# A change to a kernel

A Trainium2 kernel in raw Bass. Each change is traced through the code before it is run; then its result is given, and at the end why.

## The inputs

From the reference program:

~~~python
D_MODEL = 1024
BATCH = 1
SEQ = 256
DEPTH = 2
HEAD_DIM = 64
A_HEADS = D_MODEL // (4 * HEAD_DIM)
A_VDIM = 2 * HEAD_DIM
B_HEADS = D_MODEL // (2 * HEAD_DIM)
C_HEADS = D_MODEL // HEAD_DIM
Q_BLOCK = 128
N_GROUPS = 4
EXPERTS_PER_GROUP = 4
N_EXPERTS = N_GROUPS * EXPERTS_PER_GROUP
TOP_K = 2
D_EXPERT = D_MODEL
MOE_BLOCK = 128
EPS = 1e-6
N_EVEN = (DEPTH + 1) // 2
N_ODD = DEPTH // 2
kernel_name = 'hybrid_diff_stickbreak_fox_hmoe'
_drawn_inputs = setup_inputs
def setup_inputs(seed: int = 0) -> dict:
    key = jax.random.key(seed)
    ks = iter(jax.random.split(key, 32))
    nrm = lambda shape, scale: jax.random.normal(next(ks), shape, jnp.float32) * scale
    gain = lambda shape: 1.0 + nrm(shape, 0.02)
    d = D_MODEL
    return {
        'x': nrm((BATCH, SEQ, d), 1.0),
        'norm_mix_g': gain((DEPTH, d)),
        'norm_ffn_g': gain((DEPTH, d)),
        'ab_w_in': nrm((N_EVEN, d, 3 * d), d ** -0.5),
        'a_q_gain': gain((N_EVEN, HEAD_DIM)),
        'a_k_gain': gain((N_EVEN, HEAD_DIM)),
        'a_lam_q1': nrm((N_EVEN, HEAD_DIM), 0.1),
        'a_lam_k1': nrm((N_EVEN, HEAD_DIM), 0.1),
        'a_lam_q2': nrm((N_EVEN, HEAD_DIM), 0.1),
        'a_lam_k2': nrm((N_EVEN, HEAD_DIM), 0.1),
        'a_subln_g': gain((N_EVEN, A_VDIM)),
        'ab_w_out': nrm((N_EVEN, d, d), d ** -0.5),
        'c_w_in': nrm((N_ODD, d, 3 * d + C_HEADS), d ** -0.5),
        'c_b_f': jax.random.uniform(next(ks), (N_ODD, C_HEADS), jnp.float32, 2.0, 5.0),
        'c_q_gain': gain((N_ODD, HEAD_DIM)),
        'c_k_gain': gain((N_ODD, HEAD_DIM)),
        'c_w_out': nrm((N_ODD, d, d), d ** -0.5),
        'moe_w_group': nrm((DEPTH, d, N_GROUPS), d ** -0.5),
        'moe_b_group': nrm((DEPTH, N_GROUPS), 0.01),
        'moe_w_router': nrm((DEPTH, d, N_EXPERTS), d ** -0.5),
        'moe_b_router': nrm((DEPTH, N_EXPERTS), 0.01),
        'moe_w_gate': nrm((DEPTH, N_EXPERTS, d, D_EXPERT), d ** -0.5),
        'moe_w_up': nrm((DEPTH, N_EXPERTS, d, D_EXPERT), d ** -0.5),
        'moe_w_down': nrm((DEPTH, N_EXPERTS, D_EXPERT, d), D_EXPERT ** -0.5),
    }
def setup_inputs(seed=0):
    import zlib
    import numpy as np
    out = dict(_drawn_inputs(seed))
    spreads = {}
    factors = {'a_lam_k2': 3.506,
     'c_q_gain': 8.0,
     'c_k_gain': 5.213,
     'moe_b_group': 4.358,
     'moe_b_router': 5.781}
    for name, (base, spread) in spreads.items():
        noise = np.random.default_rng([zlib.crc32(name.encode()), seed]).standard_normal(out[name].shape)
        drawn = base * np.exp(spread * noise) if base else spread * noise
        out[name] = __import__('jax').numpy.asarray(drawn.astype(out[name].dtype))
    for name, factor in factors.items():
        out[name] = (out[name] * factor).astype(out[name].dtype)
    return out
~~~

## The kernel

This version passes the check below. Parts that the changes do not touch are left out, as marked.

~~~python
import math
from contextlib import ExitStack
import concourse.bass as bass
from concourse import mybir
F32 = mybir.dt.float32
F32R = mybir.dt.float32r
BF16 = mybir.dt.bfloat16
I32 = mybir.dt.int32
ALU = mybir.AluOpType
ACT = mybir.ActivationFunctionType
AX_X = mybir.AxisListType.X
P = 128
D = 1024
T = 256
NT = T // P
NC = D // P
HALF = D // 2
SUB = NC // 2
COLS = 512
UNITS = 6
UNIT = SUB * D
HD = 64
A_HEADS, B_HEADS, C_HEADS = 4, 8, 16
JOBS = 8
N_GROUPS, PER_GROUP = 4, 4
N_EXPERTS = N_GROUPS * PER_GROUP
NR = N_GROUPS + N_EXPERTS
RING = 8
SPARE = RING
QUAD = 4
QUAD_UNITS = QUAD * UNITS
PLACES = [(SPARE, 0) if i == RING else ((i - (i > RING)) % RING, (i - (i > RING)) // RING)
          for i in range(QUAD_UNITS)]
USES = [sum(1 for s, _ in PLACES if s == slot) for slot in range(RING + 1)]
SLOTS = 64
ROUNDS = T // SLOTS
EPS = 1e-6
NEG = -1e30
SW = 3 * P
LAYERS = 2
LAM_INIT = 0.8 - 0.6 * math.exp(-0.3 * 0)
STEPS = 2 * UNITS
SCALE = HD ** -0.5
ROOTS_EVEN = 5
EVEN_UNITS = [("norm", 0), ("norm", 4), ("v", 0), ("scaled", 8), ("plain", 12), ("v", HALF)]
ODD_UNITS = [("norm", 0), ("norm", 4), ("norm", 8), ("norm", 12), ("v", 0), ("v", HALF)]
PLAN = [EVEN_UNITS, ODD_UNITS]
class LayerSignals:
    def __init__(self, nc, ctx, layer, shared):
        def sem(name):
            return ctx.enter_context(nc.semaphore(f"{name}_{layer}"))
# ... lines 52 to 56 left out
        self.out_psum = shared["out_psum"]
        self.x_mixed = shared["x_mixed"]
        self.ht_psum = shared["ht_psum"]
        self.ht_ready = shared["ht_ready"]
# ... lines 61 to 69 left out
        self.exp_done = sem("exp_done")
# ... lines 71 to 106 left out
def trunk(nc, x, norm_mix_g, norm_ffn_g, ab_w_in, a_q_gain, a_k_gain, a_lam_q1, a_lam_k1, a_lam_q2,
          a_lam_k2, a_subln_g, ab_w_out, c_w_in, c_b_f, c_q_gain, c_k_gain, c_w_out, moe_w_group,
          moe_b_group, moe_w_router, moe_b_router, moe_w_gate, moe_w_up, moe_w_down, out):
    with ExitStack() as ctx:
        def sb(name, shape, dt=F32):
            return ctx.enter_context(nc.sbuf_tensor(name, shape, dt))
        def sem(name):
            return ctx.enter_context(nc.semaphore(name))
        def rounded(name, shape, at):
            return nc.alloc_sbuf_tensor_at(name, shape, F32R, offset=at)
# ... lines 117 to 120 left out
        x_sb = sb("x_sb", [P, NT, D])
        hn = sb("hn", [P, NT, D])
        oT = hn[:, :, :].rearrange("p a (b t) -> p (a b) t", t=T)
# ... lines 124 to 144 left out
        ident = sb("ident", [P, P])
# ... lines 146 to 160 left out
        earlier = sb("earlier", [P, PER_GROUP, PER_GROUP])
        gain_mix = sb("gain_mix", [P, LAYERS, NC])
        gain_ffn = sb("gain_ffn", [P, LAYERS, NC])
# ... lines 164 to 197 left out
        last_quads = sb("last_quads", [P, LAYERS], I32)
        qk_flat = qkT[:, :, :].rearrange("p a b -> p (a b)")
        xT = qk_flat[:, 0:512].rearrange("p (s h t) -> p s h t", s=SUB, h=2)
        take = rounded("take", [P, NT, 3 * SLOTS], attention_at + 4 * (NT * D + 512))
        giveT = [qk_flat[:, 1024 + T * i:1024 + T * (i + 1)] for i in range(2)]
        give = qk_flat[:, 768:1024].rearrange("p (t s) -> p t s", t=NT)
        gathered_sb = qk_flat[:, 1536:2048]
        sig = qk_flat[:, 2048:2560]
        hid = qk_flat[:, 2560:3072]
        hidT = qk_flat[:, 3072:3584].rearrange("p (s t) -> p s t", s=SUB)
        y_sb = qk_flat[:, 3584:4096]
        bank = [ctx.enter_context(nc.psum_tensor(f"bank{i}", [P, COLS], F32)) for i in range(8)]
        ACC, GATE, UP, Y, MISC = bank[0:4], bank[4], bank[5], bank[6], bank[7]
        O_BANK, SUM_BANK = bank[6], bank[7]
        pool_step = sem("pool_step")
        consts_made = sem("consts_made")
        act_step = sem("act_step")
        dve_step = sem("dve_step")
        x_loaded = sem("x_loaded")
        gains_loaded = sem("gains_loaded")
        params_loaded = sem("params_loaded")
        router_loaded = sem("router_loaded")
        forget_loaded = sem("forget_loaded")
        forget_zeroed = sem("forget_zeroed")
# ... lines 222 to 232 left out
        squares_summed = sem("squares_summed")
# ... lines 234 to 245 left out
        CONSTS = 20
        GAINS, PARAMS = 16 * 8, 16 * 13
        ROUTER, FORGET, WIN = 16 * 12, 16 * 9, 16 * 2
# ... lines 249 to 251 left out
        SUBLN = 4
        def is_b(layer, job):
            return layer == 0 and job >= A_HEADS
        def score_banks(layer, j):
            first = (2, 4, 0)[(j - A_HEADS) % 3] if is_b(layer, j) else 2 + 2 * (j % 2)
            return bank[first:first + 2]
        def rows(w):
            return w.rearrange("(h p s) n -> h p s n", h=2, s=SUB)
        def whole(layer, u):
            return layer == 0 and u == 0
        def split(layer, u):
            return u if layer == 0 else UNITS - 1 + u + 1
        def win_view(u):
            return ring[u][:, :].rearrange("p (c n) -> p c n", c=NC)
        def wout_view(h):
            return ring[UNITS + h][:, :].rearrange("p (c n) -> p c n", n=D)
        def expert_rhs(u, s, half):
            return ring[u][:, s * D + HALF * half:s * D + HALF * (half + 1)]
        def maps_before(layer, job):
            return job + max(0, job - A_HEADS) if layer == 0 else 2 * job
        def roots_before(layer, which):
            names = ("mix", "qk") + (("sub",) if layer == 0 else ()) + ("ffn0", "ffn1")
            return names.index(which) + 1 + ROOTS_EVEN * layer
        def place(k, u):
            return PLACES[UNITS * k + u]
        def turns(quad, k):
            return quad * QUAD + k
        def used(s, quad, k, u):
            slot, lap = place(k, u)
            return s.unit_used[slot], quad * USES[slot] + (lap + 1)
        def spread_by(layer, j):
            groups, first = norm_steps[layer], max(norm_steps[layer] + 2, STEPS - norm_steps[layer])
            return max(0, -(-groups * (j - first + 1) // (STEPS - first)))
        def spread(column, shape):
            return column.to_broadcast(shape)
        def by_chunk(normed, t, h, s):
            return normed[:, t, HALF * h:HALF * (h + 1)].rearrange("p (q s) -> p s q", s=SUB)[:, s, :]
        def gains(table, layer, h, n):
            g = table[:, layer, SUB * h:SUB * (h + 1)]
            return g.rearrange("p (c a) -> p c a", a=1).to_broadcast([P, SUB, n])
        def map_cols(i):
            return slice(0, P) if i == 0 else slice(P, SW)
        block = ctx.enter_context(nc.Block())
        @block.sync
        def _(sp):
            for t in range(NT):
                sp.dma_start(x_sb[:, t, :], x[0, t * P:(t + 1) * P, :]).then_inc(x_loaded, 16)
            def load(dst, src, signal):
                sp.dma_start(dst, src).then_inc(signal, 16)
            def load_win(layer, u):
                for h in range(2):
                    sp.dma_start(win_view(u)[:, SUB * h:SUB * (h + 1), :],
                                 rows(w_in[layer])[h, :, :, COLS * u:COLS * (u + 1)]
                                 ).then_inc(layers[layer].unit_loaded[u], 16)
            def load_wout(layer):
                for h in range(2):
                    sp.dma_start(wout_view(h), w_out[layer].rearrange("(h c p) n -> h p c n", h=2,
                                                                      p=P)[h]
                                 ).then_inc(wout_loaded, 16)
            def load_unit(layer, slot, u, e):
                w = (moe_w_gate, moe_w_up, moe_w_down)[u // 2][layer]
                src = w[bass.ds(e, 1)].rearrange("e (h p s) n -> (e h) p (s n)", h=2, s=SUB)[u % 2]
                sp.dma_start(ring[slot][:, :], src).then_inc(layers[layer].unit_loaded[slot], 16)
# ... lines 315 to 343 left out
            for layer in range(LAYERS):
# ... lines 345 to 348 left out
                load_wout(layer)
                sp.wait_ge(s.out_psum, 4 * layer + 4)
                for slot in range(UNITS, RING):
                    load_unit(layer, slot, slot - UNITS, 1)
# ... lines 353 to 378 left out
            for q in range(4):
                sp.wait_ge(layers[-1].moe_out, q + 1)
                t, h = q // 2, q % 2
                sp.dma_start(out[0, t * P:(t + 1) * P, HALF * h:HALF * (h + 1)],
                             x_sb[:, t, HALF * h:HALF * (h + 1)]).then_inc(out_stored, 16)
            sp.wait_ge(out_stored, 64)
        @block.gpsimd
        def _(pool):
            steps = [0]
            def own(ins):
                steps[0] += 1
                ins.then_inc(pool_step, 1)
                pool.wait_ge(pool_step, steps[0])
            made_before = [0]
            def made(ins):
                made_before[0] += 1
                ins.then_inc(consts_made, 1)
                pool.wait_ge(consts_made, made_before[0])
            def select(out_ap, in_ap, pattern, cmp, base, mult, fill):
                return pool.affine_select(out=out_ap, in_=in_ap, pattern=pattern, compare_op=cmp,
                                          fill=fill, base=base, channel_multiplier=mult)
            own(pool.memset(ident[:, :], 0.0))
            made(select(ident[:, :], ident[:, :], [[-1, P]], ALU.not_equal, 0, 1, 1.0))
            own(pool.memset(ident_bf[:, :], 0.0))
            made(select(ident_bf[:, :], ident_bf[:, :], [[-1, P]], ALU.not_equal, 0, 1, 1.0))
            own(pool.memset(slide[:, :], 0.0))
            for g in range(3):
                made(pool.memset(slide[0:HD, 30 + 32 * g:31 + 32 * g], 1.0))
                made(pool.memset(slide[HD:P, 31 + 32 * g:32 + 32 * g], 1.0))
            own(pool.memset(slide_all[:, :], 0.0))
            made(pool.memset(slide_all[:, 31:32], 1.0))
            made(pool.iota(dist[:, 0:P], [[-1, P]], base=0, channel_multiplier=1,
                      allow_small_or_imprecise_dtypes=True))
            made(pool.iota(dist[:, P:SW], [[-1, T]], base=P, channel_multiplier=1,
                      allow_small_or_imprecise_dtypes=True))
            own(pool.memset(mask_causal[:, :], 0.0))
            made(select(mask_causal[:, 0:P], mask_causal[:, 0:P], [[-1, P]], ALU.is_ge, 0, 1, NEG))
            made(select(mask_causal[:, 2 * P:SW], mask_causal[:, 2 * P:SW], [[-1, P]], ALU.is_ge, 0, 1,
                   NEG))
            own(pool.memset(mask_strict[:, :], 0.0))
            made(select(mask_strict[:, 0:P], mask_strict[:, 0:P], [[1, P]], ALU.is_gt, 0, -1, NEG))
            made(select(mask_strict[:, 2 * P:SW], mask_strict[:, 2 * P:SW], [[1, P]], ALU.is_gt, 0, -1,
                   NEG))
            own(pool.memset(neg_ones[:, :], -1.0))
            made(select(neg_from[:, :], neg_ones[:, :], [[-1, P]], ALU.is_ge, 0, 1, 0.0))
            own(pool.memset(ones_bf[:, :], 1.0))
            made(select(before_bf[:, :], ones_bf[:, :], [[1, P]], ALU.is_gt, 0, -1, 0.0))
            made(select(strict[:, :], ones_bf[:, :], [[1, P]], ALU.is_gt, 0, -1, 0.0))
            made(pool.iota(slot_id[:, :, :], [[0, 2], [1, SLOTS]], base=0, channel_multiplier=0,
                      allow_small_or_imprecise_dtypes=True))
            own(pool.memset(sel_head[:, :], 0.0))
            for g in range(3):
                part = sel_head[32 * g:32 * (g + 1), :]
                last = select(part, part, [[-1, 32]], ALU.not_equal, 0, 1, 1.0)
                own(last)
            made(pool.iota(desc4[:, :], [[-1, 4]], base=4, channel_multiplier=0,
                      allow_small_or_imprecise_dtypes=True))
        @block.scalar
        def _(act):
            act.preload_act_table_set("natural_log_exp_and_others")
            steps = [0]
            def own(ins):
                steps[0] += 1
                ins.then_inc(act_step, 1)
                act.wait_ge(act_step, steps[0])
            def sum_squares(s, t):
                act.activation(qk_flat[:, D * t:D * (t + 1)], x_sb[:, t, :], ACT.Square,
                               accum_out=ssq[:, t:t + 1]).then_inc(squares_summed, 1)
            def weights_high(s, u):
                act.wait_ge(s.unit_loaded[u], WIN)
                if u >= 2:
                    act.wait_ge(s.proj_psum, 2 * (u - 1))
                for h in range(2):
                    part = slice(SUB * h, SUB * (h + 1))
                    act.activation(w_high[u % 2][:, part, :], win_view(u)[:, part, :],
                                   ACT.Copy).then_inc(s.w_high, 1)
            def root_guess(s, n, r, c0, c1, scale=1.0):
                act.wait_ge(s.rsq_in, n)
                own(act.activation(root_ln[0:r, c0:c1], root_x[0:r, c0:c1], ACT.Ln, scale=scale))
                act.activation(root_y[0:r, c0:c1], root_ln[0:r, c0:c1], ACT.Exp, scale=-0.5
                               ).then_inc(s.rsq_guess, 1)
            def slots_free(layer, j):
                s = layers[layer]
                if j >= 2 and is_b(layer, j - 2):
                    act.wait_ge(s.o_psum, j - 1)
                elif j >= 2:
                    act.wait_ge(s.t_psum, maps_before(layer, j - 1))
            def exponentials(layer, j):
# ... lines 467 to 481 left out
                for m in range(2):
# ... lines 483 to 487 left out
                    for i in range(NT):
                        k = 2 * m + i
                        last = act.activation(probs[:, slot, map_cols(i)], b[:, map_cols(i)], ACT.Exp,
                                              bias=nmax[:, j % 2, k:k + 1],
                                              accum_out=rsum[:, j % 2, k:k + 1])
                    last.then_inc(s.exp_done, 1)
            def second(layer, j):
                s = layers[layer]
                if is_b(layer, j):
                    slots_free(layer, j)
                    for m in range(2):
                        slot = 2 * (j % 2) + m
                        act.wait_ge(s.t_psum, maps_before(layer, j) + m + 1)
                        act.activation(probs[:, slot, :], score_banks(layer, j)[m][:, 0:SW], ACT.Exp
                                       ).then_inc(s.exp_done, 1)
                    return
                act.wait_ge(s.t_psum, maps_before(layer, j) + 1)
                if j >= 2:
                    act.wait_ge(s.o_psum, j - 1)
                act.activation(pT[:, 2 * (j % 2), :], bank[0][:, 0:SW], ACT.Copy).then_inc(s.pt_act, 1)
            def output(layer, j):
                s = layers[layer]
                act.wait_ge(s.o_psum, j + 1)
                act.activation(oT[:, j, :], O_BANK[:, 0:T], ACT.Copy).then_inc(s.o_ready, 1)
                if layer == 0 and j < A_HEADS:
                    act.wait_ge(s.o_ready, j + 1)
                    act.activation(o_squares[:, j, :], oT[:, j, :], ACT.Square
                                   ).then_inc(s.o_squared, 1)
            for layer in range(LAYERS):
# ... lines 517 to 526 left out
                act.wait_ge(s.ht_psum, 8 * layer + 4)
                act.wait_ge(s.ht_ready, 8 * layer + 4)
                for h in range(2):
                    part = slice(SUB * h, SUB * (h + 1))
# ... lines 531 to 533 left out
                for j in range(STEPS):
# ... lines 535 to 551 left out
                    if j == norm_steps[layer]:
                        root_guess(s, roots_before(layer, "qk"), 96, 0, T)
                        if layer == 0:
                            act.wait_ge(lam_sums, 1)
                            act.activation(lam_s[:, 2:4], lam_s[:, 0:2], ACT.Exp).then_inc(lam_exp, 1)
                for i in range(JOBS + 2):
                    if i < JOBS:
                        exponentials(layer, i)
                    if 1 <= i < JOBS + 1:
                        second(layer, i - 1)
                    if i >= 2:
                        output(layer, i - 2)
                    if layer == 0 and i == JOBS:
                        root_guess(s, roots_before(layer, "sub"), 32, 0, T)
                for t in range(NT):
                    for h in range(2):
                        act.wait_ge(s.x_mixed, 4 * layer + 2 * t + h + 1)
                        act.activation(qk_flat[:, HALF * h:HALF * (h + 1)],
                                       x_sb[:, t, HALF * h:HALF * (h + 1)], ACT.Square,
                                       accum_out=ssq[:, 2 * t + h:2 * t + h + 1]
                                       ).then_inc(squares_summed, 1)
                    root_guess(s, roots_before(layer, f"ffn{t}"), P, t, t + 1, 1.0 / D)
                    act.wait_ge(s.hn_ready, 4 * layer + NT + t + 1)
                    act.activation(fn_high[:, t, :], x_sb[:, t, :], ACT.Copy,
                                   scale=root_y[:, t:t + 1]).then_inc(rows_high, 1)
                act.wait_ge(rt_shift, layer + 1)
                act.activation(rt[:, 2], rt[:, 1], ACT.Exp).then_inc(rt_exp, 1)
                def leave_gathered(n):
                    act.wait_ge(s.gathered, n)
                    act.activation(gathered_sb, MISC[:, :], ACT.Copy).then_inc(s.gather_out, 1)
# ... lines 582 to 588 left out
                with act.Fori(0, last_quad + 1) as quad:
                    for k in range(QUAD):
# ... lines 591 to 597 left out
                        act.activation(y_sb, Y[:, :], ACT.Copy).then_inc(s.y_ready, 1)
        @block.vector
        def _(dve):
            steps = [0]
            def own(ins):
                steps[0] += 1
                ins.then_inc(dve_step, 1)
                dve.wait_ge(dve_step, steps[0])
            ts, tt, stt = nc.vector.tensor_scalar, nc.vector.tensor_tensor, nc.vector.scalar_tensor_tensor
            def root(s, n, src, r, c0, c1, count):
                xs, ys, tmp = root_x[0:r, c0:c1], root_y[0:r, c0:c1], root_t[0:r, c0:c1]
                ts(xs, src, 1.0 / count, EPS, ALU.mult, ALU.add).then_inc(s.rsq_in, 1)
                dve.wait_ge(s.rsq_guess, n)
                own(stt(tmp, xs, -0.5, ys, ALU.mult, ALU.mult))
                own(tt(tmp, tmp, ys, ALU.mult))
                return stt(ys, tmp, 1.5, ys, ALU.add, ALU.mult)
            def leave_transposed(layer, n, table, groups, first_bank):
                s = layers[layer]
                for g in groups:
                    t, h = g // 2, g % 2
                    dve.wait_ge(s.ht_psum, 8 * layer + 4 * n + g + 1)
                    tt(hT[:, SUB * h:SUB * (h + 1), P * t:P * (t + 1)],
                       bank[first_bank + g][:, :].rearrange("p (c t) -> p c t", c=SUB),
                       gains(table, layer, h, P), ALU.mult).then_inc(s.ht_ready, 1)
            def mix_norm(layer):
                s = layers[layer]
                dve.wait_ge(squares_summed, 3 * NT * layer + NT)
                own(root(s, roots_before(layer, "mix"), ssq[:, 0:NT], P, 0, NT, D))
                for t in range(NT):
                    ts(hn[:, t, :], x_sb[:, t, :], root_y[:, t:t + 1], None, ALU.mult
                       ).then_inc(s.hn_ready, 1)
                if layer == 0:
                    dve.wait_ge(gains_loaded, GAINS)
                leave_transposed(layer, 0, gain_mix, range(4), 2)
            def mixed_and_normed(layer):
                s = layers[layer]
                def add(q):
                    dve.wait_ge(s.out_psum, 4 * layer + q + 1)
                    xq = x_sb[:, q // 2, HALF * (q % 2):HALF * (q % 2 + 1)]
                    tt(xq, bank[2 + q][:, :], xq, ALU.add).then_inc(s.x_mixed, 1)
                def norm(t):
                    xs, ys, tmp = root_x[:, t:t + 1], root_y[:, t:t + 1], root_t[:, t:t + 1]
                    dve.wait_ge(squares_summed, 3 * NT * layer + NT + 2 * (t + 1))
                    stt(xs, ssq[:, 2 * t:2 * t + 1], D * EPS, ssq[:, 2 * t + 1:2 * t + 2], ALU.add,
                        ALU.add).then_inc(s.rsq_in, 1)
                    dve.wait_ge(s.rsq_guess, roots_before(layer, f"ffn{t}"))
                    own(stt(tmp, xs, -0.5 / D, ys, ALU.mult, ALU.mult))
                    own(tt(tmp, tmp, ys, ALU.mult))
                    stt(ys, tmp, 1.5, ys, ALU.add, ALU.mult).then_inc(s.hn_ready, 1)
                def low(t):
                    dve.wait_ge(s.hn_ready, 4 * layer + NT + t + 1)
                    dve.wait_ge(rows_high, NT * layer + t + 1)
                    stt(fn_low[:, t, :], x_sb[:, t, :], root_y[:, t:t + 1],
                        fn_high[:, t, :].bitcast(F32), ALU.mult, ALU.subtract).then_inc(rows_low, 1)
                add(0)
                add(1)
                norm(0)
                low(0)
                for t in range(NT):
                    for side in (0, 2):
                        ts(take[:, t, SLOTS * side:SLOTS * (side + 1)], slot_id[:, 0, :], -1.0, None,
                           ALU.is_equal)
                add(2)
                leave_transposed(layer, 1, gain_ffn, (0, 1), 0)
                add(3)
                leave_transposed(layer, 1, gain_ffn, (2, 3), 0)
                norm(1)
                return low
            def make_tables():
                dve.wait_ge(params_loaded, PARAMS)
                dve.wait_ge(consts_made, CONSTS)
                own(ts(g_qk[:, :, 0:1], g_qk[:, :, 0:1], SCALE, None, ALU.mult))
                own(ts(g_sub[:, :], g_sub[:, :], 1.0 - LAM_INIT, None, ALU.mult))
                for m in range(2):
                    last = tt(lam_prod[:, m, :], lam_in[:, 2 * m, :], lam_in[:, 2 * m + 1, :], ALU.mult)
                own(last)
                nc.vector.tensor_reduce(lam_s[:, 0:2], lam_prod, AX_X, ALU.add).then_inc(lam_sums, 1)
                for h in range(A_HEADS):
                    slope = 2.0 ** (-8.0 * (h + 1) / A_HEADS)
                    stt(bias_a[:, h, :], dist, -slope, mask_causal[:, :], ALU.mult, ALU.add
                        ).then_inc(tables_made, 1)
                dve.wait_ge(lam_exp, 1)
                own(tt(neg_lam[:, :], lam_s[:, 3:4], lam_s[:, 2:3], ALU.subtract))
                own(ts(neg_lam[:, :], neg_lam[:, :], -LAM_INIT, None, ALU.add))
# ... lines 682 to 695 left out
            def second(layer, j):
                s = layers[layer]
                slot = 2 * (j % 2)
                if is_b(layer, j):
# ... lines 700 to 707 left out
                    return
                dve.wait_ge(s.exp_done, 2 * j + 2)
                own(nc.vector.reciprocal(rinv[:, j % 2, :], rsum[:, j % 2, :]))
                if layer == 0:
# ... lines 712 to 727 left out
            def third(layer, j):
                s = layers[layer]
                if layer == 0:
                    return
                dve.wait_ge(s.t_psum, maps_before(layer, j) + 2)
                if j >= 2:
                    dve.wait_ge(s.o_psum, j - 1)
                nc.vector.tensor_copy(pT[:, 2 * (j % 2) + 1, :], bank[1][:, 0:SW]).then_inc(s.pt_dve, 1)
            def tokens_low(layer):
                for h in range(2):
                    part = slice(SUB * h, SUB * (h + 1))
                    dve.wait_ge(tokens_high, 2 * layer + h + 1)
                    tt(h_low[:, part, :], hT[:, part, :], h_high[:, part, :].bitcast(F32),
                       ALU.subtract).then_inc(tokens_low_made, 1)
            def weights_low(layer, u):
                s = layers[layer]
                for h in range(2):
                    part = slice(SUB * h, SUB * (h + 1))
                    dve.wait_ge(s.w_high, 2 * split(layer, u) + h - 1)
                    tt(w_low[u][:, part, :], win_view(u)[:, part, :],
                       w_high[u % 2][:, part, :].bitcast(F32), ALU.subtract).then_inc(s.w_low, 1)
# ... lines 749 to 768 left out
            def first_of(row_max, values, out_ap):
                own(tt(rt[:, 3], values, spread(row_max, [P, NT, 4]), ALU.is_equal))
                d = desc4[:, :].rearrange("p (a k) -> p a k", a=1).to_broadcast([P, NT, 4])
                own(tt(rt[:, 4], rt[:, 3], d, ALU.mult))
                own(nc.vector.tensor_reduce(rt[:, 5, :, 0:1], rt[:, 4], AX_X, ALU.max))
                own(tt(out_ap, d, spread(rt[:, 5, :, 0:1], [P, NT, 4]), ALU.is_equal))
# ... lines 775 to 795 left out
                def pairs(k):
                    return beats[:, k].rearrange("p t (e j) -> p t e j", e=PER_GROUP)
# ... lines 798 to 856 left out
            def make_take(layer, n):
                for t in range(NT):
                    last = ts(take[:, t, SLOTS:2 * SLOTS], slot_id[:, 0, :],
                              slot_of[:, t, bass.ds(n, 1)], None, ALU.is_equal)
                last.then_inc(layers[layer].take_ready, 1)
            def make_give(layer, n):
                for t in range(NT):
                    last = ts(give[:, t, :], slot_id[:, :, :].rearrange("p a b -> p (a b)"),
                              slot_of[:, t, bass.ds(n, 1)], weight_of[:, t, bass.ds(n, 1)],
                              ALU.is_equal, ALU.mult)
                last.then_inc(layers[layer].give_ready, 1)
            def leave_tokens(layer, n):
                g = gain_ffn[:, layer, :].rearrange("p (h s a) -> p s h a", h=2, a=1)
                dve.wait_ge(layers[layer].xt_psum, n)
                tt(xT, MISC[:, :].rearrange("p (s h t) -> p s h t", s=SUB, h=2),
                   g.to_broadcast([P, SUB, 2, SLOTS]), ALU.mult).then_inc(layers[layer].xt_ready, 1)
# ... lines 873 to 877 left out
            own(nc.vector.memset(wf3[:, :, :], 0.0))
            nc.vector.memset(b_f[:, :], 0.0).then_inc(forget_zeroed, 1)
            nc.vector.memset(slot_of[:, :, ROUNDS * N_EXPERTS:], -1.0).then_inc(forget_zeroed, 1)
            for layer in range(LAYERS):
                s = layers[layer]
# ... lines 883 to 888 left out
                for j in range(STEPS):
# ... lines 890 to 905 left out
                    if kind == "scaled":
                        ts(dst, bank[j % 2][:, :], SCALE, None, ALU.mult).then_inc(s.proj_out, 1)
                    else:
                        nc.vector.tensor_copy(dst, bank[j % 2][:, :]).then_inc(s.proj_out, 1)
                    if to_split and j == 0:
                        weights_low(layer, to_split)
# ... lines 912 to 956 left out
                with dve.Fori(0, last_quad + 1) as quad:
                    for k in range(QUAD):
                        make_take(layer, turns(quad, k + 1))
                        dve.wait_ge(s.gate_exp, turns(quad, k + 1))
                        ts(sig, sig, 1.0, None, ALU.add).then_inc(s.gate_step, 1)
                        dve.wait_ge(s.gate_step, quad * (2 * QUAD) + (2 * k + 1))
                        nc.vector.reciprocal(sig, sig).then_inc(s.gate_step, 1)
                        dve.wait_ge(s.gate_step, quad * (2 * QUAD) + (2 * k + 2))
                        tt(sig, GATE[:, :], sig, ALU.mult).then_inc(s.gate_act, 1)
# ... lines 966 to 969 left out
                        dve.wait_ge(s.hidT_psum, turns(quad, k + 1))
                        nc.vector.tensor_copy(hidT, UP[:, :].rearrange("p (s t) -> p s t", s=SUB)
                                              ).then_inc(s.hidT_ready, 1)
                        dve.wait_ge(s.giveT_psum, turns(quad, k + 1))
                        make_give(layer, turns(quad, k + 1))
                for q in range(4):
                    dve.wait_ge(s.scattered, last_quad * (4 * QUAD) + (4 * (QUAD - 1) + q + 1))
                    nc.vector.tensor_copy(x_sb[:, q // 2, HALF * (q % 2):HALF * (q % 2 + 1)],
                                          ACC[q][:, :]).then_inc(s.moe_out, 1)
        @block.tensor
        def _(pe):
            mm = nc.tensor.matmul
            def tokens_across(layer, n, groups, first_bank):
                s = layers[layer]
                for g in groups:
                    t, h = g // 2, g % 2
                    if n == 0:
                        pe.wait_ge(s.hn_ready, 4 * layer + t + 1)
                    else:
                        pe.wait_ge(s.x_mixed, 4 * layer + g + 1)
                    for c in range(SUB):
                        last = nc.tensor.transpose(bank[first_bank + g][:, P * c:P * (c + 1)],
                                                   by_chunk((hn, x_sb)[n], t, h, c), ident[:, :])
                    last.then_inc(s.ht_psum, 1)
            def scores(layer, j):
                s = layers[layer]
                banks = score_banks(layer, j)
                if layer == 0:
                    cq, ck = (j, A_HEADS + j) if j < A_HEADS else (4 + j, 8 + j)
                else:
                    cq, ck = j, JOBS + j
                if is_b(layer, j) and j == A_HEADS + 2:
                    pe.wait_ge(s.pt_act, A_HEADS)
                elif is_b(layer, j) and j > A_HEADS + 2:
                    pe.wait_ge(s.exp_done, 2 * (j - 2))
                elif j >= 2:
                    pe.wait_ge(s.exp_done, 2 * (j - 1))
                if is_b(layer, j):
                    for m in range(2):
                        r = slice(HD * m, HD * (m + 1))
                        mm(banks[m][:, 0:T], qkT[r, ck, 0:P], qkT[r, cq, 0:T], start=True,
                           stop=False, skip_group_check=True)
                    for m in range(2):
                        r = slice(HD * m, HD * (m + 1))
                        mm(banks[m][:, T:SW], qkT[r, ck, P:T], qkT[r, cq, P:T], start=False,
                           stop=False, skip_group_check=True).then_inc(s.scores_psum, 1)
                    return
                for m in range(2):
                    if layer == 0:
                        mm(banks[m][:, 0:SW], ident_bf[:, :], bias_a[:, j, :], start=True, stop=False,
                           skip_group_check=True)
                        continue
                    mm(banks[m][:, 0:SW], ident_bf[:, :], mask_causal[:, :], start=True, stop=False,
                       skip_group_check=True)
                    head = sel_head[:, 2 * j + m:2 * j + m + 1]
                    for i in range(NT):
                        keys = P * (i + 1)
                        mm(banks[m][:, map_cols(i)], head.to_broadcast([96, P]), cum_neg[:, 0:keys],
                           start=False, stop=False, skip_group_check=True)
                        mm(banks[m][:, map_cols(i)], cum_pos[:, P * i:P * (i + 1)],
                           head.to_broadcast([96, keys]), start=False, stop=False,
                           skip_group_check=True)
                for i in range(NT):
                    for m in range(2):
                        r = slice(HD * m, HD * (m + 1))
                        last = mm(banks[m][:, map_cols(i)], qkT[r, cq, P * i:P * (i + 1)],
                                  qkT[r, ck, 0:P * (i + 1)], start=False, stop=(i == NT - 1),
                                  skip_group_check=True)
                        if i == NT - 1:
                            last.then_inc(s.scores_psum, 1)
            def across(layer, j):
                s = layers[layer]
                n = maps_before(layer, j)
                for m in range(maps_before(layer, j + 1) - n):
                    slot = 2 * (j % 2) + m
                    pe.wait_ge(s.p_ready, n + m + 1)
                    if is_b(layer, j):
                        b, soft = score_banks(layer, j)[m], pT[:, slot, :]
                        mm(b[:, 0:SW], neg_from[:, :], soft, start=False, stop=False,
                           skip_group_check=True)
                        mm(b[:, P:T], neg_ones[:, :], soft[:, T:SW], start=False, stop=False,
                           skip_group_check=True)
                        mm(b[:, 0:SW], ident_bf[:, :], mask_strict[:, :], start=False, stop=True,
                           skip_group_check=True).then_inc(s.t_psum, 1)
                        continue
                    if j >= 1:
                        pe.wait_ge(s.pt_dve if m else s.pt_act, j)
                    for k in range(3):
                        last = nc.tensor.transpose(bank[m][:, P * k:P * (k + 1)],
                                                   probs[:, slot, P * k:P * (k + 1)], ident[:, :])
                    last.then_inc(s.t_psum, 1)
            def weighted_values(layer, j):
                s = layers[layer]
                if is_b(layer, j):
                    pe.wait_ge(s.exp_done, 2 * j + 2)
                else:
                    pe.wait_ge(s.pt_act, j + 1)
# ... lines 1067 to 1074 left out
                else:
                    at = HALF + P * (j - A_HEADS) if layer == 0 else P * j
                    heads = [(slice(HD * m, HD * (m + 1)), at + HD * m, HD) for m in range(2)]
                for k in range(NT):
                    for m, (r, col, n) in enumerate(heads):
                        w = source[:, slot + m, 0:T] if k == 0 else source[:, slot + m, T:SW]
                        last = mm(O_BANK[r, P * k:T], v_sb[:, k, col:col + n], w, start=(k == 0),
                                  stop=(k == NT - 1), skip_group_check=True)
                last.then_inc(s.o_psum, 1)
            def sub_sum(s, j):
                pe.wait_ge(s.o_squared, j + 1)
                mm(SUM_BANK[0:32, 0:T], slide_all[:, 31 - j:63 - j], o_squares[:, j, :],
                   start=(j == 0), stop=(j == SUBLN - 1)).then_inc(s.o_sumsq, 1)
            pe.wait_ge(consts_made, CONSTS)
            for layer in range(LAYERS):
                s = layers[layer]
                tokens_across(layer, 0, range(4), 2)
                pe.wait_ge(s.ht_ready, 8 * layer + 4)
                if layer == 1:
                    pe.wait_ge(forget_loaded, FORGET)
                    for c in range(NC):
                        last = mm(O_BANK[0:96, 0:T], wf3[:, c, :], hT[:, c, :], start=(c == 0),
                                  stop=(c == NC - 1))
                    last.then_inc(s.forget_psum, 1)
                normed = norm_steps[layer]
                def spread_roots(g0, g1):
                    for g in range(g0, g1):
                        if g >= 4:
                            pe.wait_ge(s.root_applied, g - 3)
                        for c in range(2):
                            for m in range(2):
                                k = 2 * (2 * g + c) + m
                                last = mm(bank[2 + g % 4][HD * m:HD * (m + 1), T * c:T * (c + 1)],
                                          sel_head[:, k:k + 1].to_broadcast([96, HD]),
                                          root_parts[:, :], start=True, stop=True)
                        last.then_inc(s.root_spread, 1)
# ... lines 1111 to 1159 left out
                pe.wait_ge(s.proj_out, STEPS)
                for i in range(JOBS + 2):
                    if i < JOBS:
                        scores(layer, i)
                    if i >= 2:
                        weighted_values(layer, i - 2)
                    if 1 <= i < JOBS + 1:
                        across(layer, i - 1)
                    if layer == 0 and 3 <= i < 3 + SUBLN:
                        sub_sum(s, i - 3)
                if layer == 0:
                    pe.wait_ge(s.root_done, 2)
                    for g in range(2):
                        for c in range(2):
                            h = 2 * g + c
                            last = mm(bank[g][:, T * c:T * (c + 1)],
                                      ident[0:32, h:h + 1].to_broadcast([32, P]), root_y[0:32, :],
                                      start=True, stop=True)
                        last.then_inc(s.sub_spread, 1)
                    pe.wait_ge(s.sub_applied, 2)
                pe.wait_ge(wout_loaded, 32 * (layer + 1))
                pe.wait_ge(s.o_ready, JOBS)
                pe.wait_ge(s.exp_done, 2 * JOBS)
                for q in range(4):
                    t, h = q // 2, q % 2
                    for c in range(NC):
                        last = mm(bank[2 + q][:, :], oT[:, c, P * t:P * (t + 1)],
                                  wout_view(c // SUB)[:, c % SUB, HALF * h:HALF * (h + 1)], start=(c == 0),
                                  stop=(c == NC - 1))
                    last.then_inc(s.out_psum, 1)
                    if q == 2:
                        tokens_across(layer, 1, (0, 1), 0)
                if layer == 0:
                    pe.wait_ge(router_loaded, ROUTER)
                tokens_across(layer, 1, (2,), 0)
                for i in range(NT):
                    for h in range(2):
                        if i == 1 and h == 0:
                            tokens_across(layer, 1, (3,), 0)
                        pe.wait_ge(s.ht_ready, 8 * layer + 4 + 2 * i + h + 1)
                        for c in range(SUB * h, SUB * (h + 1)):
                            last = mm(MISC[:, NR * i:NR * (i + 1)], hT[:, c, P * i:P * (i + 1)],
                                      w_rt[:, layer, c, :], start=(c == 0), stop=(c == NC - 1))
                last.then_inc(logits_psum, 1)
                for q in range(4):
                    last = mm(ACC[q][:, :], ident[:, :],
                              x_sb[:, q // 2, HALF * (q % 2):HALF * (q % 2 + 1)], start=True,
                              stop=False, skip_group_check=True)
                pe.wait_ge(chosen, layer + 1)
                ranks = [(0, [(before_bf, 0)]), (1, [(ones_bf, 0), (before_bf, 1)]),
                         (2, [(ones_bf, 0), (ones_bf, 1)])]
                for k, terms in ranks:
                    for n, (w, t) in enumerate(terms):
                        last = mm(Y[:, N_EXPERTS * k:N_EXPERTS * (k + 1)], w[:, :], chosen_bf[:, t, :],
                                  start=(n == 0), stop=(n == len(terms) - 1))
                last.then_inc(rank_psum, 1)
                def gather(n):
                    pe.wait_ge(s.take_ready, n)
                    for t in range(NT):
                        for i, part in enumerate((fn_high, fn_low)):
                            for h in range(2):
                                side = SLOTS * (1 - h)
                                last = mm(MISC[:, :], take[:, t, side:side + P],
                                          part[:, t, HALF * h:HALF * (h + 1)],
                                          start=(t == 0 and i == 0 and h == 0),
                                          stop=(t == NT - 1 and i == 1 and h == 1))
                    last.then_inc(s.gathered, 1)
                def tokens_out(n):
                    pe.wait_ge(s.gather_out, n)
                    for c in range(SUB):
                        part = gathered_sb.rearrange("p (q s) -> p s q", s=SUB)[:, c, :]
                        last = nc.tensor.transpose(MISC[:, P * c:P * (c + 1)], part, ident[:, :])
                    last.then_inc(s.xt_psum, 1)
                def two_halves(b, left, quad, turn, units):
                    for h, u in enumerate(units):
                        slot, lap = place(turn, u)
                        pe.wait_ge(s.unit_loaded[slot], quad * (USES[slot] * 16)
                                   + ((WIN if slot < UNITS else 0) + 16 * (lap + 1)))
                        for k in range(SUB):
                            for half in range(2):
                                last = mm(b[SLOTS * half:SLOTS * (half + 1), :], left(h, k),
                                          expert_rhs(slot, k, half), start=(h == 0 and k == 0),
                                          stop=(h == 1 and k == SUB - 1))
                        last.then_inc(s.unit_used[slot], 1)
                def scatter(count, k):
                    pe.wait_ge(s.y_ready, count)
                    pe.wait_ge(s.giveT_ready, count)
                    for t in range(NT):
                        for half in range(2):
                            r = slice(SLOTS * half, SLOTS * (half + 1))
                            last = mm(ACC[2 * t + half][:, :], giveT[k % 2][r, P * t:P * (t + 1)],
                                      y_sb[r, :], start=False, stop=False, skip_group_check=True)
                            last.then_inc(s.scattered, 1)
# ... lines 1253 to 1288 left out
INPUTS = ["x", "norm_mix_g", "norm_ffn_g", "ab_w_in", "a_q_gain", "a_k_gain", "a_lam_q1", "a_lam_k1",
# ... lines 1290 to 1292 left out
def kernel(**inputs):
# ... lines 1294 to 1298 left out
    for name in INPUTS:
        a = np.ascontiguousarray(inputs[name])
        arrays[f"in_{name}"] = a
        args.append(nc.dram_tensor(f"in_{name}", a.shape, mybir.dt.from_np(a.dtype),
                                   kind="ExternalInput").ap())
    args.append(nc.dram_tensor("out_0", (1, T, D), F32, kind="ExternalOutput").ap())
# ... lines 1305 to 1308 left out
~~~

## The check

Each version is built for the chip and then run in the instruction-level simulator with its race detector on. The run must end, and the outputs must be finite and agree with the reference within bounds. A version can fail by a data race, a semaphore race, a deadlock, NaN or inf, wrong values, a read of memory that it has not written, or a refusal by the build. The simulator fills memory that was never written with NaN and refuses most reads of bytes that still belong to an earlier tile.

## Change 1, to the kernel above

~~~diff
--- before.py
+++ after.py
@@ -209,6 +209,7 @@
         bank = [ctx.enter_context(nc.psum_tensor(f"bank{i}", [P, COLS], F32)) for i in range(8)]
         ACC, GATE, UP, Y, MISC = bank[0:4], bank[4], bank[5], bank[6], bank[7]
         O_BANK, SUM_BANK = bank[6], bank[7]
+        MIXED_T = [bank[4], bank[5], bank[6], bank[4]]
         pool_step = sem("pool_step")
         consts_made = sem("consts_made")
         act_step = sem("act_step")
@@ -611,13 +612,13 @@
                 own(stt(tmp, xs, -0.5, ys, ALU.mult, ALU.mult))
                 own(tt(tmp, tmp, ys, ALU.mult))
                 return stt(ys, tmp, 1.5, ys, ALU.add, ALU.mult)
-            def leave_transposed(layer, n, table, groups, first_bank):
+            def leave_transposed(layer, n, table, groups, banks):
                 s = layers[layer]
                 for g in groups:
                     t, h = g // 2, g % 2
                     dve.wait_ge(s.ht_psum, 8 * layer + 4 * n + g + 1)
                     tt(hT[:, SUB * h:SUB * (h + 1), P * t:P * (t + 1)],
-                       bank[first_bank + g][:, :].rearrange("p (c t) -> p c t", c=SUB),
+                       banks[g][:, :].rearrange("p (c t) -> p c t", c=SUB),
                        gains(table, layer, h, P), ALU.mult).then_inc(s.ht_ready, 1)
             def mix_norm(layer):
                 s = layers[layer]
@@ -628,13 +629,13 @@
                        ).then_inc(s.hn_ready, 1)
                 if layer == 0:
                     dve.wait_ge(gains_loaded, GAINS)
-                leave_transposed(layer, 0, gain_mix, range(4), 2)
+                leave_transposed(layer, 0, gain_mix, range(4), bank[2:6])
             def mixed_and_normed(layer):
                 s = layers[layer]
-                def add(q):
+                def leave(q):
                     dve.wait_ge(s.out_psum, 4 * layer + q + 1)
                     xq = x_sb[:, q // 2, HALF * (q % 2):HALF * (q % 2 + 1)]
-                    tt(xq, bank[2 + q][:, :], xq, ALU.add).then_inc(s.x_mixed, 1)
+                    nc.vector.tensor_copy(xq, ACC[q][:, :]).then_inc(s.x_mixed, 1)
                 def norm(t):
                     xs, ys, tmp = root_x[:, t:t + 1], root_y[:, t:t + 1], root_t[:, t:t + 1]
                     dve.wait_ge(squares_summed, 3 * NT * layer + NT + 2 * (t + 1))
@@ -649,18 +650,18 @@
                     dve.wait_ge(rows_high, NT * layer + t + 1)
                     stt(fn_low[:, t, :], x_sb[:, t, :], root_y[:, t:t + 1],
                         fn_high[:, t, :].bitcast(F32), ALU.mult, ALU.subtract).then_inc(rows_low, 1)
-                add(0)
-                add(1)
+                leave(0)
+                leave(1)
                 norm(0)
                 low(0)
                 for t in range(NT):
                     for side in (0, 2):
                         ts(take[:, t, SLOTS * side:SLOTS * (side + 1)], slot_id[:, 0, :], -1.0, None,
                            ALU.is_equal)
-                add(2)
-                leave_transposed(layer, 1, gain_ffn, (0, 1), 0)
-                add(3)
-                leave_transposed(layer, 1, gain_ffn, (2, 3), 0)
+                leave(2)
+                leave_transposed(layer, 1, gain_ffn, (0, 1), MIXED_T)
+                leave(3)
+                leave_transposed(layer, 1, gain_ffn, (2, 3), MIXED_T)
                 norm(1)
                 return low
             def make_tables():
@@ -979,7 +980,7 @@
         @block.tensor
         def _(pe):
             mm = nc.tensor.matmul
-            def tokens_across(layer, n, groups, first_bank):
+            def tokens_across(layer, n, groups, banks):
                 s = layers[layer]
                 for g in groups:
                     t, h = g // 2, g % 2
@@ -987,8 +988,10 @@
                         pe.wait_ge(s.hn_ready, 4 * layer + t + 1)
                     else:
                         pe.wait_ge(s.x_mixed, 4 * layer + g + 1)
+                        if g == 3:
+                            pe.wait_ge(s.ht_ready, 8 * layer + 4 + 1)
                     for c in range(SUB):
-                        last = nc.tensor.transpose(bank[first_bank + g][:, P * c:P * (c + 1)],
+                        last = nc.tensor.transpose(banks[g][:, P * c:P * (c + 1)],
                                                    by_chunk((hn, x_sb)[n], t, h, c), ident[:, :])
                     last.then_inc(s.ht_psum, 1)
             def scores(layer, j):
@@ -1088,7 +1091,7 @@
             pe.wait_ge(consts_made, CONSTS)
             for layer in range(LAYERS):
                 s = layers[layer]
-                tokens_across(layer, 0, range(4), 2)
+                tokens_across(layer, 0, range(4), bank[2:6])
                 pe.wait_ge(s.ht_ready, 8 * layer + 4)
                 if layer == 1:
                     pe.wait_ge(forget_loaded, FORGET)
@@ -1167,6 +1170,12 @@
                         across(layer, i - 1)
                     if layer == 0 and 3 <= i < 3 + SUBLN:
                         sub_sum(s, i - 3)
+                def residual(q):
+                    mm(ACC[q][:, :], ident[:, :], x_sb[:, q // 2, HALF * (q % 2):HALF * (q % 2 + 1)],
+                       start=True, stop=False, skip_group_check=True)
+                pe.wait_ge(s.exp_done, 2 * JOBS)
+                residual(2)
+                residual(3)
                 if layer == 0:
                     pe.wait_ge(s.root_done, 2)
                     for g in range(2):
@@ -1179,32 +1188,29 @@
                     pe.wait_ge(s.sub_applied, 2)
                 pe.wait_ge(wout_loaded, 32 * (layer + 1))
                 pe.wait_ge(s.o_ready, JOBS)
-                pe.wait_ge(s.exp_done, 2 * JOBS)
+                residual(0)
+                residual(1)
                 for q in range(4):
                     t, h = q // 2, q % 2
                     for c in range(NC):
-                        last = mm(bank[2 + q][:, :], oT[:, c, P * t:P * (t + 1)],
-                                  wout_view(c // SUB)[:, c % SUB, HALF * h:HALF * (h + 1)], start=(c == 0),
-                                  stop=(c == NC - 1))
+                        last = mm(ACC[q][:, :], oT[:, c, P * t:P * (t + 1)],
+                                  wout_view(c // SUB)[:, c % SUB, HALF * h:HALF * (h + 1)], start=False,
+                                  stop=False, skip_group_check=True)
                     last.then_inc(s.out_psum, 1)
                     if q == 2:
-                        tokens_across(layer, 1, (0, 1), 0)
+                        tokens_across(layer, 1, (0, 1), MIXED_T)
                 if layer == 0:
                     pe.wait_ge(router_loaded, ROUTER)
-                tokens_across(layer, 1, (2,), 0)
+                tokens_across(layer, 1, (2,), MIXED_T)
                 for i in range(NT):
                     for h in range(2):
                         if i == 1 and h == 0:
-                            tokens_across(layer, 1, (3,), 0)
+                            tokens_across(layer, 1, (3,), MIXED_T)
                         pe.wait_ge(s.ht_ready, 8 * layer + 4 + 2 * i + h + 1)
                         for c in range(SUB * h, SUB * (h + 1)):
                             last = mm(MISC[:, NR * i:NR * (i + 1)], hT[:, c, P * i:P * (i + 1)],
                                       w_rt[:, layer, c, :], start=(c == 0), stop=(c == NC - 1))
                 last.then_inc(logits_psum, 1)
-                for q in range(4):
-                    last = mm(ACC[q][:, :], ident[:, :],
-                              x_sb[:, q // 2, HALF * (q % 2):HALF * (q % 2 + 1)], start=True,
-                              stop=False, skip_group_check=True)
                 pe.wait_ge(chosen, layer + 1)
                 ranks = [(0, [(before_bf, 0)]), (1, [(ones_bf, 0), (before_bf, 1)]),
                          (2, [(ones_bf, 0), (ones_bf, 1)])]
~~~

### Trace

1. Hunks in order.
 - `MIXED_T = [bank[4], bank[5], bank[6], bank[4]]` is new.
 - `leave_transposed` (DVE) and `tokens_across` (PE) take a list of banks. The mix calls pass `bank[2:6]`, the ffn calls `MIXED_T`.
 - `add(q)` becomes `leave(q)`, which copies `ACC[q]` into the x_sb quarter and still increments `x_mixed`.
 - For `n == 1, g == 3`, PE gains `pe.wait_ge(s.ht_ready, 8 * layer + 4 + 1)`.
 - `residual(q)` is new. Quarters 2 and 3 are issued after `exp_done`, before the sub-norm spread; 0 and 1 after `o_ready`.
 - The out projection moves from banks 2..5 to `ACC` (banks 0..3) with `start=False`.
 - The later identity loop into `ACC` is removed.

2. Mix calls. Old bank: `bank[first_bank + g]` with 2, giving 2, 3, 4, 5. New: `bank[2:6][g]`, the same four. `range(4)` indexes all of it. Closed.

3. Does the projection add onto x, or onto stale data? `residual(q)` writes all 512 columns on 128 partitions with `start=True`. The Trainium skill's PSUM page says such a matmul clears the bits over the bank and the written quadrants, overwrites and sets the bits; a later one without the flag accumulates. Between `residual(2)` and the projection of q = 2, PE writes only banks 0 and 1 (`sub_spread`, layer 0), plus residuals 0 and 1 and projections of q = 0 and 1. No other start touches banks 2 or 3. Banks 0 and 1 get their residual after `sub_spread`. So `ACC[q]` = x + sum over c = 0..7 of the projection, as `add` made it.

4. Are banks 2 and 3 free at `residual(2)`? In layer 0, `score_banks` gives j = 4 banks 2,3; j = 5 banks 4,5; j = 6 banks 0,1; j = 7 banks 2,3. Job 7's last reader is the ACT exponential incrementing `exp_done`; total 2 * 8 = 16, and PE waits for 16. In layer 1, j = 6 has banks 2,3 and j = 7 banks 4,5; 16 covers both. DVE reads of scores lie in left-out lines (`first`, part of `second`). Their products gate the later steps: the printed exponential takes `nmax` as bias, and `across` waits on `p_ready`. The wait that formerly guarded projections into 2 and 3 is this same `exp_done`, only moved earlier. What of `sub_applied`, `o_ready` and `wout_loaded`, which no longer stand in front of it? They concern banks 0/1, bank 6 and the ring, not banks 2/3.

5. Banks 0 and 1 at `residual(0)`, `residual(1)`. Layer 0: the spread is read by DVE, and `pe.wait_ge(s.sub_applied, 2)` precedes; job 6's exponentials are within 16. Layer 1: the last `across(7)` transposes fill banks 0 and 1, read by ACT (`pt_act`) and DVE (`pt_dve`). `weighted_values` waits `pt_act` at j + 1; the DVE half of that wait falls in left-out lines, but its matmul consumes what `third` writes, and `o_ready` = 8 follows that matmul. The old code put the first ffn transposes into these banks; the need there was equal.

6. Does `residual` read x_sb when it is valid? Layer 0: PE waited `hn_ready` 1 and 2, which DVE raised after `squares_summed`, itself from ACT reading x_sb. Layer 1: x_sb comes from the `moe_out` copies; the squares and `hn_ready` 5 and 6 follow in the same chain. Next writer is `leave(q)`, after `out_psum` 4 * layer + q + 1. That is a completion increment of a matmul issued after all four residuals, and the TensorE page says matmuls start and complete in program order. Operands are F32 on both sides, as in the removed loop.

7. Do projection, transposes and DVE deadlock? PE: q = 0, 1, 2 raise `out_psum` to 3, then groups 0 and 1 wait `x_mixed` 1 and 2. DVE `leave(0)` and `leave(1)` need `out_psum` 1 and 2, so both pass. `norm(0)` and `low(0)` need ACT squares and rows, which need only `x_mixed` 1 and 2. `leave(2)` needs `out_psum` 3, already raised. `leave_transposed` (0, 1) needs the transposes just issued. PE then issues q = 3, `leave(3)` gets 4, group 2 needs `x_mixed` 3. Group 3 needs `x_mixed` 4 and `ht_ready` 5. Nothing circular.

8. Bank 4 is used twice in `MIXED_T`. Group 0's DVE read is the fifth `ht_ready` of layer 0 (four from mix) and the thirteenth of layer 1: 8 * 0 + 5 = 5, 8 * 1 + 5 = 13, matching the new wait. The increments all come from DVE in order. In addition PE has already waited `ht_ready` 5 and 6 for the router's i = 0. Group 3 cannot overwrite or collide.

9. Banks 4, 5, 6 before and after. Before: 4 and 5 held scores, closed by `exp_done` 16; 6 is `O_BANK`, whose last ACT copy is `o_ready` 8, waited for before the projection. After: `Y` (bank 6) takes the rank matmuls, issued after PE waited `ht_ready` 7 (group 2) and 8 (group 3). `GATE` (4) and `UP` (5) come later still. Router logits go to bank 7, which `MIXED_T` does not contain.

10. With the late loop gone, does anything spoil `ACC` before `scatter`? Printed PE writes from the projection to the first scatter go to banks 4, 5, 6 (transposes), 7 (logits, gather, tokens) and 6 (ranks). Bits in banks 0..3 stay set, so `scatter` with `start=False` adds onto x + attention, the value the removed loop loaded. Could a scatter collide with a `leave` read? Group g waits `x_mixed` 4 * layer + g + 1; after group 3 all four copies are complete, and scatter follows on PE.

11. `leave` reading an accumulation left open: the PSUM page says that hardware allows a synchronised read of a partial sum mid-group, and the residual and projection matmuls into `ACC` carry `skip_group_check=True`. The final `moe_out` copy likewise reads `ACC` after `stop=False` matmuls. `tensor_copy` from one PSUM input to F32 SBUF is legal for VectorE. Mid-run overlap, such as DVE reading bank 0 while PE writes bank 1, is on different banks.

12. Rounding: x enters the sum first rather than last, a change of float32 order only. Removed `last` assignments are replaced before use by the rank loop. `residual` is defined within the layer loop before its calls.

13. Forecast: no fault is met on the printed lines. The riskiest new access is group 3's rewrite of bank 4 after DVE's read, closed by `pe.wait_ge(s.ht_ready, 8 * layer + 4 + 1)`. The next is the early residual into banks 2 and 3, closed by `pe.wait_ge(s.exp_done, 2 * JOBS)`. The version is expected to pass.

Verdict before the run: it passes the check (chance of passing: 90 in 100).

### Result

The version passed the check. It also gave the right result on a Trainium2 chip.

## Why change 1 passed

A near version failed with a data race:

~~~text
PsumBankConflict: PSUM bank conflict (core 0): Activation READ(bank0) and the earlier DVE READ(bank0) both use PSUM bank 0, partitions 0-31, and nothing orders them: the earlier instruction is DVE instruction #126 and engine Activation is only synchronized with DVE instructions through #125.
Prior Instruction I-1441 : DVE TensorCopy wait:S[out_psum]>=1 out=[dt.float32@x_sb_set:[[2048, 128], [1, 512]]] in=[dt.float32@bank0_set:[[512, 128], [1, 512]]]  update:S[x_mixed]++1
[cut]
~~~

From that version to this one:

~~~diff
--- before.py
+++ after.py
@@ -567,7 +567,7 @@
                 for t in range(NT):
                     for h in range(2):
-                        act.wait_ge(s.out_psum, 4 * layer + 2 * t + h + 1)
-                        act.activation(qk_flat[:, HALF * h:HALF * (h + 1)], ACC[2 * t + h][:, :],
-                                       ACT.Square,
+                        act.wait_ge(s.x_mixed, 4 * layer + 2 * t + h + 1)
+                        act.activation(qk_flat[:, HALF * h:HALF * (h + 1)],
+                                       x_sb[:, t, HALF * h:HALF * (h + 1)], ACT.Square,
                                        accum_out=ssq[:, 2 * t + h:2 * t + h + 1]
                                        ).then_inc(squares_summed, 1)
~~~

The new `leave(q)` reads `ACC[q]` on VectorE, and ScalarE needs the same numbers at that moment for the squares. The line that keeps them apart is `act.wait_ge(s.x_mixed, 4 * layer + 2 * t + h + 1)`, with `x_sb[:, t, HALF * h:HALF * (h + 1)]` as the operand. `x_mixed` is raised by the copy itself, so ScalarE starts after that copy and reads SBUF instead of the bank. Change 1 leaves these ACT lines as they were.

The near version waited for `out_psum` and squared `ACC[2 * t + h][:, :]`. VectorE's `leave` waits for the same signal, so two engines read bank 0 with no order between them. The message names exactly this: an Activation read of bank0 against I-1441, the DVE TensorCopy that waits `out_psum` >= 1 and raises `x_mixed`; ACT was synchronized only through DVE instruction #125 and the copy is #126.

The rule is in the message and in the Trainium skill's PSUM page: two engines may not use one bank and quadrant at once, reads against reads included.

The reuse of bank 4 is held by `pe.wait_ge(s.ht_ready, 8 * layer + 4 + 1)` (5, then 13), a wait that the router's own `ht_ready` waits for i = 0 already imply, and the early residuals by `pe.wait_ge(s.exp_done, 2 * JOBS)` (16). Versions without those waits: not run.

The trace in hindsight. The forecast was right. Steps 3, 4 and 8 carry it: the bits stay set from `residual`, banks 2 and 3 are free after `exp_done` 16, and bank 4 is read before group 3.

Step 7 is false in "ACT squares and rows, which need only `x_mixed` 1 and 2". Only the squares wait on that. In layer 0 the root guess waits `rsq_in` 4 and the rows wait `hn_ready` 3. `norm(0)` raises both before `low(0)` waits for the rows, so there is still no cycle.

Step 3's list of the PE writes between `residual(2)` and the projection of q = 2 leaves out `residual(3)`, a start on bank 3. It clears no bits of bank 2 and is bank 3's own first write, so the conclusion stands.

ScalarE against `leave` on one bank was never tested as a bank conflict; step 7 touches its wait only in passing. The score reads in step 4 and the `pt_dve` wait in step 5 rested on left-out lines; the passing run shows no conflict there.

To carry over. When a change makes one engine evacuate a PSUM bank, check every other engine that needs the same values: its read should be ordered with the evacuation, for instance by a wait on the evacuation's own signal, as waits of both engines on the matmul's signal alone leave two reads of one bank unordered.
